# A change to a kernel

A Trainium2 kernel in Tile. Each change is traced through the code before it is run; then its result is given, and at the end why.

## The inputs

From the reference program:

~~~python
D_MODEL = 1024
BATCH = 1
SEQ = 1024
DEPTH = 2
GRID_W = 64
ROPE_THETA = 10000.0
Q_BLOCK = 128
EPS = 1e-6
GQA_HEADS = 8
GQA_KV_HEADS = 2
GQA_GROUP = GQA_HEADS // GQA_KV_HEADS
GQA_HEAD_DIM = D_MODEL // 16
GQA_Q_W = GQA_HEADS * GQA_HEAD_DIM
GQA_KV_W = GQA_KV_HEADS * GQA_HEAD_DIM
MLA_HEADS = 8
MLA_NOPE_DIM = D_MODEL // 16
MLA_ROPE_DIM = D_MODEL // 32
MLA_V_DIM = D_MODEL // 16
MLA_QK_DIM = MLA_NOPE_DIM + MLA_ROPE_DIM
MLA_Q_RANK = (3 * D_MODEL) // 8
MLA_KV_RANK = D_MODEL // 4
MLA_OUT_W = MLA_HEADS * MLA_V_DIM
D_FF = 4 * D_MODEL
SPLIT_SIZES = (GQA_Q_W, GQA_KV_W, GQA_KV_W, MLA_Q_RANK, MLA_KV_RANK, MLA_ROPE_DIM, 2 * D_MODEL)
IN_W = sum(SPLIT_SIZES)
SPLIT_POINTS = [int(v) for v in np.cumsum(SPLIT_SIZES)[:-1]]
kernel_name = "hybrid_gqa_mla_sandwich_encoder"
_drawn_inputs = setup_inputs
def setup_inputs(seed: int = 0) -> dict:
    key = jax.random.key(seed)
    ks = jax.random.split(key, 20)
    f32 = jnp.float32
    def w(k, fan_in, fan_out):
        return jax.random.normal(k, (DEPTH, fan_in, fan_out), f32) * fan_in ** -0.5
    def gain(k, n):
        return 1.0 + 0.05 * jax.random.normal(k, (DEPTH, n), f32)
    return {
        "x": jax.random.normal(ks[0], (BATCH, SEQ, D_MODEL), f32),
        "w_in": w(ks[1], D_MODEL, IN_W),
        "b_gate": 0.1 * jax.random.normal(ks[2], (DEPTH, 2 * D_MODEL), f32),
        "q_norm_g": gain(ks[3], GQA_HEAD_DIM),
        "k_norm_g": gain(ks[4], GQA_HEAD_DIM),
        "q_a_norm_g": gain(ks[5], MLA_Q_RANK),
        "kv_a_norm_g": gain(ks[6], MLA_KV_RANK),
        "w_q_up": w(ks[7], MLA_Q_RANK, MLA_HEADS * MLA_QK_DIM),
        "w_kv_up": w(ks[8], MLA_KV_RANK, MLA_HEADS * (MLA_NOPE_DIM + MLA_V_DIM)),
        "w_branch_a": w(ks[9], GQA_Q_W, D_MODEL),
        "w_branch_b": w(ks[10], MLA_OUT_W, D_MODEL),
        "w_o": w(ks[11], D_MODEL, D_MODEL),
        "w_ffn_up": w(ks[12], D_MODEL, D_FF),
        "w_ffn_down": w(ks[13], D_FF, D_MODEL),
        "pre_mix_g": gain(ks[14], D_MODEL),
        "post_mix_g": gain(ks[15], D_MODEL),
        "pre_ffn_g": gain(ks[16], D_MODEL),
        "post_ffn_g": gain(ks[17], D_MODEL),
    }
def setup_inputs(seed=0):
    import zlib
    import numpy as np
    out = dict(_drawn_inputs(seed))
    spreads = {}
    factors = {'k_norm_g': 2.802, 'q_a_norm_g': 4.168}
    for name, (base, spread) in spreads.items():
        noise = np.random.default_rng([zlib.crc32(name.encode()), seed]).standard_normal(out[name].shape)
        drawn = base * np.exp(spread * noise) if base else spread * noise
        out[name] = __import__('jax').numpy.asarray(drawn.astype(out[name].dtype))
    for name, factor in factors.items():
        out[name] = (out[name] * factor).astype(out[name].dtype)
    return out
~~~

## The kernel

This version passes the check below.

~~~python
import math
from contextlib import ExitStack
import concourse.bass as bass
import concourse.tile as tile
from concourse import mybir
from concourse.masks import make_identity
from concourse._compat import with_exitstack
F16 = mybir.dt.float16
F32 = mybir.dt.float32
I32 = mybir.dt.int32
AF = mybir.ActivationFunctionType
ALU = mybir.AluOpType
AX = mybir.AxisListType
PSUM = bass.MemoryType.PSUM
DRAM = bass.MemoryType.DRAM
EPS = 1e-6
TC_ARGS = dict(schedule_with_timeline_sim=True)
PSC = 16384.0
ENGINES = {mybir.EngineType.PE, mybir.EngineType.DVE, mybir.EngineType.Activation, mybir.EngineType.Pool}
NM = 30
NPT = 6
NP = 4
NST = 2
NW = 4
NG = 4
@with_exitstack
def tile_hybrid_encoder(
    ctx: ExitStack,
    tc: tile.TileContext,
    x, w_in, b_gate, q_norm_g, k_norm_g, q_a_norm_g, kv_a_norm_g,
    w_q_up, w_kv_up, w_branch_a, w_branch_b, w_o, w_ffn_up, w_ffn_down,
    pre_mix_g, post_mix_g, pre_ffn_g, post_ffn_g,
    cos_a, sin_a, cos_b, sin_b,
    out,
):
    nc = tc.nc
    V, S, G, TE, SY = nc.vector, nc.scalar, nc.gpsimd, nc.tensor, nc.sync
    depth = w_in.shape[0]
    D = 1024
    sb = ctx.enter_context(tc.tile_pool(name="sb", bufs=1))
    ps = ctx.enter_context(tc.tile_pool(name="ps", bufs=1, space=PSUM))
    dr = ctx.enter_context(tc.tile_pool(name="dr", bufs=1, space=DRAM))
    cnt = [0]
    def nm(s):
        cnt[0] += 1
        return f"{s}_{cnt[0]}"
    def mt(shape, dt=F16):
        return sb.tile(shape, dt, tag="m", name=nm("m"), bufs=NM)
    def ptt(shape, dt=F16):
        return sb.tile(shape, dt, tag="pt", name=nm("pt"), bufs=NPT)
    def wt(shape, dt=F16):
        return sb.tile(shape, dt, tag="w", name=nm("w"), bufs=NW)
    def wk(shape=(128, 1024), dt=F32):
        return sb.tile(list(shape), dt, tag="p", name=nm("p"), bufs=NP)
    def gt(shape, dt=F32):
        return sb.tile(shape, dt, tag="g", name=nm("g"), bufs=NG)
    def sm(n=1, dt=F32):
        if n <= 4:
            return sb.tile([128, 4], dt, tag="sm", name=nm("sm"), bufs=40)[:, :n]
        return sb.tile([128, 16], dt, tag="sm16", name=nm("sm16"), bufs=8)[:, :n]
    def sc(n=1):
        assert n <= 4
        return sb.tile([128, 4], F32, tag="sc", name=nm("sc"), bufs=16)[:, :n]
    def lay(n):
        return sb.tile([128, 4], F32, tag="lay", name=nm("lay"), bufs=48)[:, :n]
    def psA(cols=1024):
        return ps.tile([128, 1024], F32, tag="A", name=nm("A"), bufs=2)[:, :cols]
    def psB():
        return ps.tile([128, 4, 128], F32, tag="B", name=nm("B"), bufs=2)
    def psC():
        return ps.tile([128, 512], F32, tag="C", name=nm("C"), bufs=1)
    def psD():
        return ps.tile([128, 512], F32, tag="D", name=nm("D"), bufs=1)
    ident = sb.tile([128, 128], F32, tag="ident", name="ident")
    make_identity(nc, ident)
    ones = sb.tile([128, 128], F32, tag="ones", name="ones")
    V.memset(ones, 1.0)
    cosb = sb.tile([128, 8, 32], F32, tag="cosb", name="cosb")
    sinb = sb.tile([128, 8, 32], F32, tag="sinb", name="sinb")
    SY.dma_start(out=cosb, in_=cos_b.rearrange("(b p) d -> p b d", p=128))
    SY.dma_start(out=sinb, in_=sin_b.rearrange("(b p) d -> p b d", p=128))
    def ts(o, i, s1, op0, s2=None, op1=None, e=V):
        if op1 is None:
            e.tensor_scalar(out=o, in0=i, scalar1=s1, scalar2=None, op0=op0)
        else:
            e.tensor_scalar(out=o, in0=i, scalar1=s1, scalar2=s2, op0=op0, op1=op1)
    def tt(o, a, b, op, e=V):
        e.tensor_tensor(out=o, in0=a, in1=b, op=op)
    def mul(o, a, b, e=V):
        tt(o, a, b, ALU.mult, e)
    def sub(o, a, b, e=V):
        tt(o, a, b, ALU.subtract, e)
    def add(o, a, b, e=V):
        tt(o, a, b, ALU.add, e)
    def stt(o, a, s, b, op0, op1):
        V.scalar_tensor_tensor(out=o, in0=a, scalar=s, in1=b, op0=op0, op1=op1)
    def act(o, i, f=AF.Copy, **k):
        S.activation(o, i, f, **k)
    def pow2(b2, n, s, inv):
        t = sm(n, I32)
        ts(t, b2.bitcast(I32), 24, ALU.logical_shift_right)
        if s is not None:
            ts(s.bitcast(I32), t, -8388608.0, ALU.mult, 204.0 * 8388608.0, ALU.add)
        if inv is not None:
            ts(inv.bitcast(I32), t, 8388608.0, ALU.mult, 50.0 * 8388608.0, ALU.add)
    def rsqrt(v, n, scale=None):
        u = sm(n, I32)
        ts(u, v.bitcast(I32), -0.5, ALU.mult, float(0x5F1FFFF9), ALU.add)
        y = u.bitcast(F32)
        def yyv(y):
            h = sm(n)
            if n == 1:
                stt(h, y, v, y, ALU.mult, ALU.mult)
            else:
                mul(h, y, y)
                mul(h, h, v)
            return h
        c, y1 = sm(n), sm(n)
        ts(c, yyv(y), -0.703952253, ALU.mult, 0.703952253 * 2.38924456, ALU.add)
        mul(y1, y, c)
        h = yyv(y1)
        p, y2 = sm(n), sm(n)
        ts(p, h, 0.375, ALU.mult, -1.25, ALU.add)
        if n == 1:
            ts(p, p, h, ALU.mult, 1.875, ALU.add)
        else:
            mul(p, p, h)
            ts(p, p, 1.875, ALU.add)
        if scale is None:
            mul(y2, y1, p)
        else:
            stt(y2, p, scale, y1, ALU.mult, ALU.mult)
        return y2
    def bcast(ap, n):
        return ap.to_broadcast([128, n])
    def wprep_steps(blocks, alloc, res):
        nb = len(blocks)
        fs = lay(nb)
        sts, hs, ls = [], [], []
        for i, b in enumerate(blocks):
            _, nk, n = b.shape
            st = sb.tile([128, 2048], F32, tag="st", name=nm("st"), bufs=NST)
            st = st[:, : nk * n].rearrange("p (k n) -> p k n", n=n)
            SY.dma_start(out=st, in_=b)
            h, lo = alloc([128, nk, n]), alloc([128, nk, n])
            act(h, st, AF.Square, accum_out=fs[:, i : i + 1])
            sts.append(st), hs.append(h), ls.append(lo)
            yield 1
        pd = psB()[:, 0, :]
        for i in range(nb):
            TE.matmul(pd[:, 0:1], ones, fs[:, i : i + 1], start=(i == 0), stop=(i == nb - 1))
        f2, s, inv = lay(1), lay(1), lay(1)
        V.tensor_copy(out=f2, in_=pd[:, 0:1])
        pow2(f2, 1, s, inv)
        res += [hs, ls, inv, f2]
        yield 1
        for st, h, lo in zip(sts, hs, ls):
            act(h, st, AF.Copy, scale=s)
            stt(lo, st, s, h, ALU.mult, ALU.subtract)
            yield 1
    def wprep(blocks, alloc):
        res = []
        for _ in wprep_steps(blocks, alloc, res):
            pass
        return res
    def load_gain(gd, n, alloc=mt):
        g = alloc([128, n], F32)
        SY.dma_start(out=g, in_=gd.unsqueeze(0).broadcast_to([128, n]))
        return g
    def gain_b2(g, n, k):
        m, b = sm(), lay(1)
        V.tensor_reduce(out=m, in_=g, axis=AX.X, op=ALU.max, apply_absolute_value=True)
        mul(b, m, m)
        ts(b, b, float(k), ALU.mult)
        return b
    def transposes(src, n, w=128):
        tp = psB()
        for i in range(n):
            TE.transpose(tp[:w, i, :], src[:, i * w : (i + 1) * w], ident)
        return tp
    def utiles():
        return {(kh, th, hl): mt([128, 4, 512]) for th in range(2) for kh in range(2) for hl in range(2)}
    def rstd(srcs, k):
        n = len(srcs)
        ss, v = sm(n), sm(n)
        for i, src in enumerate(srcs):
            act(gt([128, 1024], F16), src, AF.Square, accum_out=ss[:, i : i + 1])
        ts(v, ss, 1.0 / k, ALU.mult, EPS, ALU.add)
        return rsqrt(v, n)
    def prenorm(tb0, xts, uns, g, su, U):
        n = len(xts)
        rs = sm(n)
        ts(rs, rstd(xts, D), su, ALU.mult)
        for i in range(n):
            tb = tb0 + i
            th, c0 = tb // 4, (tb % 4) * 128
            un = uns[i]
            stt(un, xts[i], rs[:, i : i + 1], g, ALU.mult, ALU.mult)
            for kh in range(2):
                tp = transposes(un[:, kh * 512 : (kh + 1) * 512], 4)
                h = U[kh, th, 0][:, :, c0 : c0 + 128]
                act(h, tp)
                sub(U[kh, th, 1][:, :, c0 : c0 + 128], tp, h)
    def postnorm(tb0, srcs, g, xsrc, xdst, e):
        xts = []
        for i in range(len(srcs)):
            xt = wk()
            SY.dma_start(out=xt, in_=xsrc[(tb0 + i) * 128 : (tb0 + i + 1) * 128, :])
            xts.append(xt)
        r = rstd(srcs, D)
        for i, t in enumerate(srcs):
            stt(t, t, r[:, i : i + 1], g, ALU.mult, ALU.mult)
            add(t, t, xts[i], e)
            SY.dma_start(out=xdst[(tb0 + i) * 128 : (tb0 + i + 1) * 128, :], in_=t)
        return xts
    def kview(w, k0, nk, c0, n):
        return w[k0 * 128 : (k0 + nk) * 128, c0 : c0 + n].rearrange("(k p) n -> p k n", p=128)
    def mm3(o, lh, ll, rh, rl, first, last):
        TE.matmul(o, lh, rh, start=first, stop=False)
        TE.matmul(o, lh, rl, start=False, stop=False)
        TE.matmul(o, ll, rh, start=False, stop=last)
    x1 = [dr.tile([1024, D], F32, tag=f"x1{i}", name=f"x1{i}") for i in range(depth)]
    x2 = [dr.tile([1024, D], F32, tag=f"x2{i}", name=f"x2{i}") for i in range(depth - 1)] + [out]
    gates_d = [dr.tile([16, 128, 1024], F32, tag=f"gd{i}", name=f"gd{i}") for i in range(depth)]
    def mix_weights(l):
        return [wprep([kview(w_in[l], 0, 8, cb * 256, 256)], wt) for cb in range(2)]
    def mixer(l, U, su_inv, b2u, w1, wnext):
        wi = w_in[l]
        g2 = mt([128, 2, 64], F32)
        SY.dma_start(out=g2[:, 0, :], in_=q_norm_g[l].unsqueeze(0).broadcast_to([128, 64]))
        SY.dma_start(out=g2[:, 1, :], in_=k_norm_g[l].unsqueeze(0).broadcast_to([128, 64]))
        cs = mt([128, 2, 8, 64], F32)
        SY.dma_start(out=cs[:, 0], in_=cos_a.rearrange("(b p) d -> p b d", p=128))
        SY.dma_start(out=cs[:, 1], in_=sin_a.rearrange("(b p) d -> p b d", p=128))
        tabs = []
        sqk, iqk = lay(2), lay(2)
        for i in range(2):
            b2 = gain_b2(g2[:, i, :], 64, 64)
            pow2(b2, 1, sqk[:, i : i + 1], iqk[:, i : i + 1])
            ts(g2[:, i, :], g2[:, i, :], sqk[:, i : i + 1], ALU.mult)
            tb_ = mt([128, 2, 8, 64], F32)
            mul(tb_[:, 0], cs[:, 0], g2[:, i, :].unsqueeze(1).to_broadcast([128, 8, 64]))
            o = tb_[:, 1].rearrange("p b (a h d) -> p b a h d", a=2, h=2)
            s_ = cs[:, 1].rearrange("p b (a h d) -> p b a h d", a=2, h=2)
            gg = g2[:, i, :].rearrange("p (a h d) -> p a h d", a=2, h=2)
            for h in range(2):
                mul(o[:, :, :, h, :], s_[:, :, :, h, :], gg[:, :, 1 - h, :].unsqueeze(1).to_broadcast([128, 8, 2, 16]))
            tabs.append(tb_)
        kapA = lay(2)
        mul(kapA[:, 0:1], iqk[:, 0:1], iqk[:, 1:2])
        ts(kapA[:, 1:2], kapA[:, 0:1], -0.125, ALU.mult)
        ts(kapA[:, 0:1], kapA[:, 0:1], 0.125, ALU.mult)
        Q = {}
        KHH = KLL = VA = None
        ivA = lay(1)
        wg = []
        for cb in range(3):
            (wh,), (wl,), winv, f2 = w1[cb]
            if cb == 1:
                wq = wprep([kview(wi, 4 * i, 4, 768, 384) for i in range(2)], ptt)
            elif cb == 2:
                wkv = wprep([kview(wi, 4 * i, 4, 1152, 288) for i in range(2)], mt)
            c = sc()
            mul(c, winv, su_inv)
            nh = 4 if cb < 2 else 2
            n = nh * 64
            tab = tabs[0] if cb < 2 else tabs[1]
            if cb < 2:
                for th in range(2):
                    Q[cb, th] = mt([128, 4, 512])
            else:
                KHH, KLL = mt([128, 2, 1024]), mt([128, 2, 1024])
                VA = mt([128, 2, 8, 128])
                b2, sv, cv = sm(), sc(), sc()
                mul(b2, f2, b2u)
                pow2(b2, 1, sv, ivA)
                mul(cv, c, sv)
            for th in range(2):
                z, b_ = wk([128, 4, n]), wk([128, 4, n])
                for t in range(4):
                    tb, c0 = th * 4 + t, t * 128
                    pa = psA(256)
                    for k in range(8):
                        mm3(pa, U[k // 4, th, 0][:, k % 4, c0 : c0 + 128], U[k // 4, th, 1][:, k % 4, c0 : c0 + 128],
                            wh[:, k, :], wl[:, k, :], k == 0, k == 7)
                    act(z[:, t, :], pa[:, :n], AF.Copy, scale=c)
                    if cb == 2:
                        act(VA[:, 0, tb, :], pa[:, 128:256], AF.Copy, scale=cv)
                        stt(VA[:, 1, tb, :], pa[:, 128:256], cv, VA[:, 0, tb, :], ALU.mult, ALU.subtract)
                hh = 4 * nh
                act(b_, z, AF.Square)
                ss, v = sm(hh), sm(hh)
                V.tensor_reduce(out=ss, in_=b_.rearrange("p t (h d) -> p (t h) d", d=64), axis=AX.X, op=ALU.add)
                ts(v, ss, 1.0 / 64, ALU.mult, EPS, ALU.add)
                r = rsqrt(v, hh)
                q3 = z.rearrange("p t (h d) -> p (t h) d", d=64)
                mul(q3, q3, r.unsqueeze(2).to_broadcast([128, hh, 64]))
                q6 = z.rearrange("p t (h a e d) -> p t h a e d", h=nh, a=2, e=2)
                b6 = b_.rearrange("p t (h a e d) -> p t h a e d", h=nh, a=2, e=2)
                sn = tab[:, 1, th * 4 : th * 4 + 4, :].rearrange("p t (a e d) -> p t a e d", a=2, e=2)
                for a in range(2):
                    for e in range(2):
                        mul(b6[:, :, :, a, e, :], q6[:, :, :, a, 1 - e, :],
                            sn[:, :, a, e, :].unsqueeze(2).to_broadcast([128, 4, nh, 16]))
                q4 = z.rearrange("p t (h d) -> p t h d", d=64)
                b4 = b_.rearrange("p t (h d) -> p t h d", d=64)
                mul(q4, q4, tab[:, 0, th * 4 : th * 4 + 4, :].unsqueeze(2).to_broadcast([128, 4, nh, 64]))
                for t in range(4):
                    tb, c0 = th * 4 + t, t * 128
                    qd = gt([128, nh, 2, 64])
                    add(qd[:, :, 0, :], q4[:, t], b4[:, t])
                    add(qd[:, :, 1, :], q4[:, t], b4[:, t], G)
                    tp = transposes(qd.rearrange("p h e d -> p (h e d)"), nh)
                    if cb < 2:
                        o = Q[cb, th][:, :, c0 : c0 + 128]
                        act(o, tp)
                        sub(o[64:128], tp[64:128], o[64:128])
                    else:
                        o = KHH[:, :, tb * 128 : (tb + 1) * 128]
                        act(o, tp[:, :2, :])
                        sub(KLL[:, :, tb * 128 : (tb + 1) * 128], tp[:, :2, :], o)
            if cb == 0:
                w1.append(wprep([kview(wi, 0, 8, 512, 256)], wt))
            else:
                wg.append(wprep([kview(wi, 0, 8, 1440 + (cb - 1) * 256, 256)], wt))
        gqk = mt([128, 640], F32)
        SY.dma_start(out=gqk[:, :384], in_=q_a_norm_g[l].unsqueeze(0).broadcast_to([128, 384]))
        SY.dma_start(out=gqk[:, 384:], in_=kv_a_norm_g[l].unsqueeze(0).broadcast_to([128, 256]))
        b2cq, b2ck = gain_b2(gqk[:, :384], 384, 384), gain_b2(gqk[:, 384:], 256, 256)
        scq, icq, sck, ick = lay(1), lay(1), lay(1), lay(1)
        pow2(b2cq, 1, scq, icq)
        pow2(b2ck, 1, sck, ick)
        qh, ql, qinv, _ = wq
        kh_, kl_, kinv, f2kr = wkv
        b2kr = lay(1)
        mul(b2kr, f2kr, b2u)
        c2, cs2 = sc(2), sc(2)
        mul(c2[:, 0:1], qinv, su_inv)
        mul(c2[:, 1:2], kinv, su_inv)
        mul(cs2[:, 0:1], c2[:, 0:1], scq)
        mul(cs2[:, 1:2], c2[:, 1:2], sck)
        CQ = {(th, hl): mt([128, 3, 512]) for th in range(2) for hl in range(2)}
        CK = [mt([128, 2, 1024]) for hl in range(2)]
        kro = sb.tile([128, 8, 32], F32, tag="kro", name=nm("kro"))
        for th in range(2):
            cns = []
            ss, v = sm(8), sm(8)
            for t in range(4):
                tb, c0 = th * 4 + t, t * 128
                pa = psA()
                for k in range(8):
                    uh = U[k // 4, th, 0][:, k % 4, c0 : c0 + 128]
                    ul = U[k // 4, th, 1][:, k % 4, c0 : c0 + 128]
                    mm3(pa[:, :384], uh, ul, qh[k // 4][:, k % 4, :], ql[k // 4][:, k % 4, :], k == 0, k == 7)
                    mm3(pa[:, 512:800], uh, ul, kh_[k // 4][:, k % 4, :], kl_[k // 4][:, k % 4, :], k == 0, k == 7)
                cn = wk()
                cns.append(cn)
                act(cn[:, 704:960], pa[:, 512:768], AF.Square, scale=c2[:, 1:2], accum_out=ss[:, 4 + t : 5 + t])
                act(cn[:, :384], pa[:, :384], AF.Square, scale=c2[:, 0:1], accum_out=ss[:, t : t + 1])
                ts(cn[:, :384], pa[:, :384], cs2[:, 0:1], ALU.mult)
                act(cn[:, 384:640], pa[:, 512:768], AF.Copy, scale=cs2[:, 1:2])
                act(cn[:, 640:672], pa[:, 768:800], AF.Copy, scale=c2[:, 1:2])
                rope_b(kro[:, tb, :].unsqueeze(1), cn[:, 640:672].unsqueeze(1), cn[:, 672:704].unsqueeze(1), tb, 1, G)
            ts(v[:, 0:4], ss[:, 0:4], 1.0 / 384, ALU.mult, EPS, ALU.add)
            ts(v[:, 4:8], ss[:, 4:8], 1.0 / 256, ALU.mult, EPS, ALU.add)
            r = rsqrt(v, 8)
            for t in range(4):
                tb, c0 = th * 4 + t, t * 128
                cn = cns[t]
                stt(cn[:, :384], cn[:, :384], r[:, t : t + 1], gqk[:, :384], ALU.mult, ALU.mult)
                stt(cn[:, 384:640], cn[:, 384:640], r[:, 4 + t : 5 + t], gqk[:, 384:], ALU.mult, ALU.mult)
                tp = transposes(cn[:, :384], 3)
                o = CQ[th, 0][:, :, c0 : c0 + 128]
                act(o, tp[:, :3, :])
                sub(CQ[th, 1][:, :, c0 : c0 + 128], tp[:, :3, :], o)
                tp = transposes(cn[:, 384:640], 2)
                o = CK[0][:, :, tb * 128 : (tb + 1) * 128]
                act(o, tp[:, :2, :])
                sub(CK[1][:, :, tb * 128 : (tb + 1) * 128], tp[:, :2, :], o)
        bg = gt([16, 128])
        SY.dma_start(out=bg, in_=b_gate[l].rearrange("(n p) -> n p", p=128))
        pd = psD()
        TE.transpose(pd[:, :16], bg, ident[:16, :16])
        nbg = sb.tile([128, 16], F32, tag="nbg", name=nm("nbg"), bufs=1)
        V.tensor_copy(out=nbg, in_=pd[:, :16])
        gate_pos = [0]
        gate_live = {}
        NGM = 32 * 24
        def gate_matmuls(n):
            for _ in range(n):
                g, i = divmod(gate_pos[0], 24)
                nb, n2, th = g // 4, g // 2 % 2, g % 2
                wh, wl = wg[nb][0][0], wg[nb][1][0]
                if i == 0:
                    gate_live[g] = psD()
                k, v = divmod(i, 3)
                lw = (wh, wh, wl)[v][:, k, n2 * 128 : (n2 + 1) * 128]
                TE.matmul(gate_live[g], lw, U[k // 4, th, (0, 1, 0)[v]][:, k % 4, :], start=(i == 0), stop=(i == 23))
                gate_pos[0] += 1
        gate_scale = {}
        def gate_out(g):
            nb, n, th = g // 4, g // 2, g % 2
            if nb not in gate_scale:
                gate_scale[nb] = lay(1)
                mul(gate_scale[nb], wg[nb][2], su_inv)
            e = gt([128, 512])
            act(e, gate_live.pop(g), AF.Identity, scale=gate_scale[nb], bias=nbg[:, n : n + 1])
            SY.dma_start(out=gates_d[l][n, :, th * 512 : (th + 1) * 512], in_=e)
        def gate_weights(nb):
            wg.append([])
            yield from wprep_steps([kview(wi, 0, 8, 1440 + nb * 256, 256)], wt, wg[nb])
        def qkA(h, qb):
            def f(o):
                st = Q[h // 4, qb // 4][:, h % 4, (qb % 4) * 128 : (qb % 4 + 1) * 128]
                for n in range(2):
                    oo = o[:, n * 512 : (n + 1) * 512]
                    TE.matmul(oo, st, KHH[:, h // 4, n * 512 : (n + 1) * 512], start=True, stop=False)
                    TE.matmul(oo, st, KLL[:, h // 4, n * 512 : (n + 1) * 512], start=False, stop=True)
            return f
        def qkB(pr, i, qb):
            def f(o):
                QK = mla[pr][0]
                q0 = (qb % 4) * 128
                qh_, ql_ = (QK[qb // 4, hl][:, i, q0 : q0 + 128] for hl in range(2))
                for n in range(2):
                    mm3(o[:, n * 512 : (n + 1) * 512], qh_, ql_, QK[n, 0][:, 2 + i, :], QK[n, 1][:, 2 + i, :], True, True)
            return f
        mla, wcache, prep = {}, {}, {}
        def mla_weights():
            w = []
            yield from wprep_steps([kview(w_kv_up[l], 0, 2, 0, 1024)], wt, w)
            (kvh,), (kvl,), kvinv, f2kv = w
            b2, b3 = sm(), sm()
            mul(b2, f2kv, b2ck)
            tt(b3, b2, b2kr, ALU.max)
            sk, ik, sv, iv = lay(1), lay(1), lay(1), lay(1)
            pow2(b3, 1, sk, ik)
            pow2(b2, 1, sv, iv)
            ckv, csk, csv = lay(1), lay(1), lay(1)
            mul(ckv, kvinv, ick)
            mul(csk, ckv, sk)
            mul(csv, ckv, sv)
            wcache["kv"] = (kvh, kvl, sk, ik, csk, csv, iv)
        def mla_qweights(i):
            w = []
            yield from wprep_steps([kview(w_q_up[l], 0, 3, i * 384, 384)], wt, w)
            (h,), (lo,), inv, f2 = w
            b2, s, iq, cq = sm(), lay(1), lay(1), lay(1)
            mul(b2, f2, b2cq)
            pow2(b2, 1, s, iq)
            mul(cq, inv, icq)
            mul(cq, cq, s)
            kap = lay(2)
            mul(kap[:, 0:1], iq, wcache["kv"][3])
            ts(kap[:, 1:2], kap[:, 0:1], -1.0 / math.sqrt(96.0), ALU.mult)
            ts(kap[:, 0:1], kap[:, 0:1], 1.0 / math.sqrt(96.0), ALU.mult)
            wcache["q", i] = (h, lo, cq, kap)
        def prep_mm(pr, tb):
            kvh, kvl = wcache["kv"][:2]
            wqh, wql, _, kap = wcache["q", pr // 2]
            if tb == 0:
                QK = {(th, hl): mt([96, 4, 512]) for th in range(2) for hl in range(2)}
                mla[pr] = (QK, mt([128, 2, 8, 128]), kap)
            qc, th, c0 = (pr % 2) * 192, tb // 4, (tb % 4) * 128
            pd = psD()
            for k in range(3):
                mm3(pd[:, :192], CQ[th, 0][:, k, c0 : c0 + 128], CQ[th, 1][:, k, c0 : c0 + 128],
                    wqh[:, k, qc : qc + 192], wql[:, k, qc : qc + 192], k == 0, k == 2)
            for k in range(2):
                mm3(pd[:, 192:448], CK[0][:, k, tb * 128 : (tb + 1) * 128], CK[1][:, k, tb * 128 : (tb + 1) * 128],
                    kvh[:, k, pr * 256 : (pr + 1) * 256], kvl[:, k, pr * 256 : (pr + 1) * 256], k == 0, k == 1)
            prep[pr, tb] = pd
        def prep_evac(pr, tb):
            _, _, sk, _, csk, csv, _ = wcache["kv"]
            cq = wcache["q", pr // 2][2]
            VB = mla[pr][1]
            pd = prep[pr, tb]
            w2 = gt([128, 512])
            qk = w2[:, :384].rearrange("p (i d) -> p i d", d=96)
            act(qk[:, 0:2, :], pd[:, :192].rearrange("p (i d) -> p i d", d=96), AF.Copy, scale=cq)
            kv = pd[:, 192:448].rearrange("p (i d) -> p i d", d=128)
            act(qk[:, 2:4, 0:64], kv[:, :, 0:64], AF.Copy, scale=csk)
            vh = VB[:, 0, tb, :].rearrange("p (i d) -> p i d", d=64)
            act(vh, kv[:, :, 64:128], AF.Copy, scale=csv)
            stt(VB[:, 1, tb, :].rearrange("p (i d) -> p i d", d=64), kv[:, :, 64:128], csv, vh,
                ALU.mult, ALU.subtract)
            for i in range(2):
                ts(qk[:, 2 + i, 64:96], kro[:, tb, :], sk, ALU.mult, 1.0, ALU.mult, G)
            tmp = w2[:, 384:448].rearrange("p (i d) -> p i d", d=32)
            rope_b(qk[:, 0:2, 64:96], qk[:, 0:2, 64:96], tmp, tb, 2, G)
            prep[pr, tb] = qk
        def prep_trans(pr, tb):
            qk = prep.pop((pr, tb))
            QK = mla[pr][0]
            th, c0 = tb // 4, (tb % 4) * 128
            tp = psB()
            for i in range(4):
                TE.transpose(tp[:96, i, :], qk[:, i, :], ident)
            o = QK[th, 0][:, :, c0 : c0 + 128]
            act(o, tp[:96])
            sub(QK[th, 1][:, :, c0 : c0 + 128], tp[:96], o)
        YA = [[mt([128, 2, 1024]) for hl in range(2)] for i in range(2)]
        YB = []
        NU = 128
        def unit(u):
            pr, q2, i, j = u // 16 % 4, u // 4 % 4, u // 2 % 2, u % 2
            if u < 64:
                return qkA(2 * pr + i, 2 * q2 + j), kapA, VA, (pr // 2) * 64, YA, pr, q2, i, j
            return qkB(pr, i, 2 * q2 + j), mla[pr][2], mla[pr][1], i * 64, YB, pr, q2, i, j
        units, live, PTs, av, pend = [], {}, {}, [], []
        def scores(u):
            units.append(unit(u))
            pa = psA()
            units[u][0](pa)
            live[u] = pa
        def bias(u):
            nb = sm()
            V.tensor_scalar(out=gt([128, 1024], F16), in0=live[u], scalar1=units[u][1][:, 1:2], scalar2=None,
                            op0=ALU.mult, op1=ALU.min, accum_out=nb)
            live[u] = (live[u], nb)
        def expo(u):
            pa, nb = live[u]
            P, su = wk(), sm()
            act(P, pa, AF.Exp, scale=units[u][1][:, 0:1], bias=nb, accum_out=su)
            live[u] = (P, su)
        def norm(u):
            P, su = live[u]
            r = sm()
            V.reciprocal(out=r, in_=su)
            ts(P, P, r, ALU.mult, 1.0, ALU.mult, G)
            live[u] = P
        def trans(u):
            P = live.pop(u)
            g, i, j = u // 4, units[u][7], units[u][8]
            if j == 0:
                PTs[g, i] = [ptt([128, 8, 256]) for hl in range(2)]
            ph, pl = PTs[g, i]
            tps = [transposes(P[:, hf * 512 : (hf + 1) * 512], 4) for hf in range(2)]
            for hf in range(2):
                act(ph[:, hf * 4 : hf * 4 + 4, j * 128 : (j + 1) * 128], tps[hf], AF.Copy, scale=PSC)
            def low():
                for hf in range(2):
                    stt(pl[:, hf * 4 : hf * 4 + 4, j * 128 : (j + 1) * 128], tps[hf], PSC,
                        ph[:, hf * 4 : hf * 4 + 4, j * 128 : (j + 1) * 128], ALU.mult, ALU.subtract)
            return low
        def av_part(g, part, pc):
            for c in range(part * 4, part * 4 + 4):
                for v, p in ((0, 0), (0, 1), (1, 0)):
                    for i in range(2):
                        VT, vc = units[g * 4 + 2 * i][2:4]
                        TE.matmul(pc[64 * i : 64 * i + 64, :256], VT[:, v, c, vc : vc + 64], PTs[g, i][p][:, c, :],
                                  start=(c == 0 and v == 0 and p == 0), stop=(c == 7 and v == 1))
            if part == 1:
                pend.append((g, pc))
        def av_out(g, pc):
            Y, pr, q2 = units[g * 4][4:7]
            o = Y[pr // 2][0][:, pr % 2, q2 * 256 : (q2 + 1) * 256]
            act(o, pc[:, :256], AF.Copy, scale=1.0 / PSC)
            stt(Y[pr // 2][1][:, pr % 2, q2 * 256 : (q2 + 1) * 256], pc[:, :256], 1.0 / PSC, o,
                ALU.mult, ALU.subtract)
        GS, TS = 47, 3
        preps = {}
        for pr, s0 in ((0, 53), (1, 66), (2, 82), (3, 98)):
            for tb in range(8):
                preps[s0 + tb] = (pr, tb)
        wtasks = {43: mla_weights, 48: lambda: mla_qweights(0), 76: lambda: mla_qweights(1), 107: wnext}
        for nb in range(2, 8):
            wtasks[(nb - 1) * 96 * GS // NGM + 1] = lambda nb=nb: gate_weights(nb)
        running = []
        with tc.manual_schedule(engines=ENGINES):
            scores(0)
            for s_ in range(NU + TS + 2):
                want = min(NGM, NGM * (s_ + 1) // GS) - gate_pos[0]
                left = 24 - gate_pos[0] % 24
                ended = None
                if 0 < left <= want:
                    ended = gate_pos[0] // 24
                    gate_matmuls(left)
                    want -= left
                low = trans(s_ - TS) if 0 <= s_ - TS < NU else None
                if s_ < NU:
                    bias(s_)
                if 0 <= s_ - 1 < NU:
                    norm(s_ - 1)
                if low:
                    low()
                if ended is not None:
                    gate_out(ended)
                while pend:
                    av_out(*pend.pop())
                if s_ - 1 in preps:
                    prep_evac(*preps[s_ - 1])
                if s_ < NU:
                    expo(s_)
                if s_ + 1 < NU:
                    scores(s_ + 1)
                if s_ - 2 in preps:
                    prep_trans(*preps[s_ - 2])
                if s_ == 63:
                    YB += [[mt([128, 2, 1024]) for hl in range(2)] for i in range(2)]
                if av:
                    av_part(*av.pop(0))
                if low and (s_ - TS) % 4 == 3:
                    pc = psC()
                    av += [((s_ - TS) // 4, part, pc) for part in range(2)]
                gate_matmuls(want)
                if s_ in preps:
                    prep_mm(*preps[s_])
                if s_ in wtasks:
                    running.append(wtasks[s_]())
                if running and next(running[0], 0) == 0:
                    running.pop(0)
            while pend:
                av_out(*pend.pop())
            for r in running:
                for _ in r:
                    pass
        return YA, ivA, YB, wcache["kv"][6]
    def rope_b(o, r, tmp, tb, nh, e_=V):
        rr = r.rearrange("p h (a e d) -> p h a e d", a=2, e=2)
        tr = tmp.rearrange("p h (a e d) -> p h a e d", a=2, e=2)
        sn = sinb[:, tb, :].rearrange("p (a e d) -> p a e d", a=2, e=2)
        for a in range(2):
            for e in range(2):
                mul(tr[:, :, a, e, :], rr[:, :, a, 1 - e, :],
                    sn[:, a, e, :].unsqueeze(1).to_broadcast([128, nh, 8]), e_)
        mul(o, r, cosb[:, tb, :].unsqueeze(1).to_broadcast([128, nh, 32]), e_)
        add(o, o, tmp, e_)
    def mid_weights(l, hold):
        ws, wo = [[], []], [[]]
        hold["mid"] = (ws, wo)
        for i, w in enumerate((w_branch_a, w_branch_b)):
            yield from wprep_steps([kview(w[l], 2 * i, 2, 0, 1024) for i in range(2)], mt, ws[i])
        yield from wo_weights(l, 0, wo[0])
    def wo_weights(l, n, res):
        return wprep_steps([kview(w_o[l], 4 * i, 4, n * 512, 512) for i in range(2)], (wt, ptt)[n], res)
    def branches(l, YA, ivA, YB, ivB, mw):
        wo = mw[1]
        wo.append([])
        for _ in wo_weights(l, 1, wo[1]):
            pass
        ws = []
        for (h, lo, inv, _), iv in zip(mw[0], (ivA, ivB)):
            c = lay(1)
            mul(c, inv, iv)
            ws.append((h, lo, c))
        res = []
        for th in range(2):
            mf = [mt([128, 2, 512], F32) for _ in range(4)]
            ms = sm(8)
            for n in range(8):
                gab = wk([128, 2, 512])
                for i in range(2):
                    SY.dma_start(out=gab[:, i, :], in_=gates_d[l][i * 8 + n, :, th * 512 : (th + 1) * 512])
                act(gab, gab, AF.Sigmoid)
                pa = psA()
                for i, Y in ((0, YA), (1, YB)):
                    wh, wl, c = ws[i]
                    for k in range(4):
                        mm3(pa[:, i * 512 : (i + 1) * 512],
                            wh[k // 2][:, k % 2, n * 128 : (n + 1) * 128], wl[k // 2][:, k % 2, n * 128 : (n + 1) * 128],
                            Y[k // 2][0][:, k % 2, th * 512 : (th + 1) * 512],
                            Y[k // 2][1][:, k % 2, th * 512 : (th + 1) * 512], k == 0, k == 3)
                for i in range(2):
                    stt(gab[:, i, :], pa[:, i * 512 : (i + 1) * 512], ws[i][2], gab[:, i, :], ALU.mult, ALU.mult)
                o = mf[n // 2][:, n % 2, :]
                add(o, gab[:, 0, :], gab[:, 1, :])
                act(gab[:, 0, :], o, AF.Square, accum_out=ms[:, n : n + 1])
            f1 = sm()
            V.tensor_reduce(out=f1, in_=ms, axis=AX.X, op=ALU.add)
            pd = psB()[:, 0, :]
            TE.matmul(pd[:, 0:1], ones, f1, start=True, stop=True)
            b2, s, inv = sm(), lay(1), lay(1)
            V.tensor_copy(out=b2, in_=pd[:, 0:1])
            pow2(b2, 1, s, inv)
            M = {(kh, hl): mt([128, 4, 512]) for kh in range(2) for hl in range(2)}
            for n in range(8):
                o = mf[n // 2][:, n % 2, :]
                h = M[n // 4, 0][:, n % 4, :]
                act(h, o, AF.Copy, scale=s)
                stt(M[n // 4, 1][:, n % 4, :], o, s, h, ALU.mult, ALU.subtract)
            res.append((M, inv))
        return res, wo
    def out_proj(l, res, wo, g_post, xsrc, g_pre, su, U):
        for tb in range(8):
            M, minv = res[tb // 4]
            c0 = (tb % 4) * 128
            pa = psA()
            mo = wk()
            c = sm(2)
            for n in range(2):
                h, lo, winv, _ = wo[n]
                for k in range(8):
                    mh, ml = M[k // 4, 0][:, k % 4, c0 : c0 + 128], M[k // 4, 1][:, k % 4, c0 : c0 + 128]
                    mm3(pa[:, n * 512 : (n + 1) * 512], mh, ml, h[k // 4][:, k % 4, :], lo[k // 4][:, k % 4, :],
                        k == 0, k == 7)
            for n in range(2):
                mul(c[:, n : n + 1], minv, wo[n][2])
                act(mo[:, n * 512 : (n + 1) * 512], pa[:, n * 512 : (n + 1) * 512], AF.Copy, scale=c[:, n : n + 1])
            uns = postnorm(tb, [mo], g_post, xsrc, x1[l], V)
            prenorm(tb, [mo], uns, g_pre, su, U)
    def up_weights(l, ch, b, alloc):
        return wprep([kview(w_ffn_up[l], 0, 8, ch * 512 + b * 256, 256)], alloc)
    def down_weights(l, ch):
        return wprep([kview(w_ffn_down[l], ch * 4 + 2 * i, 2, 0, 1024) for i in range(2)], ptt)
    def ffn(l, U, su_inv, wup0, wnext, tail):
        NCH = 8
        acc = [None] * 8
        st = {}
        wup, wdn = {0: wup0, 1: [up_weights(l, 1, b, wt) for b in range(2)]}, {}
        wdn[0] = down_weights(l, 0)
        def up(ch):
            hf, hs = [], lay(4)
            wu = wup.pop(ch)
            for b in range(2):
                (wh,), (wl,), winv, _ = wu[b]
                c = sc()
                mul(c, winv, su_inv)
                for f in range(2):
                    pa = psA()
                    for ths in ((0,), (1,)) if ch == 0 else ((0, 1),):
                        for k in range(8):
                            for (a, r) in ((0, 0), (0, 1), (1, 0)):
                                lw = (wh, wl)[a][:, k, f * 128 : (f + 1) * 128]
                                for th in ths:
                                    TE.matmul(pa[:, th * 512 : (th + 1) * 512], lw, U[k // 4, th, r][:, k % 4, :],
                                              start=(k == 0 and a == 0 and r == 0), stop=(k == 7 and a == 1))
                    h = mt([128, 1024], F32)
                    act(h, pa, AF.Relu, scale=c)
                    act(h, h, AF.Square, accum_out=hs[:, b * 2 + f : b * 2 + f + 1])
                    hf.append(h)
                if 0 < ch < NCH - 1:
                    wup.setdefault(ch + 1, []).append(up_weights(l, ch + 1, b, wt))
            h2 = sm(4)
            mul(h2, hs, hs)
            f1, b2, s, inv = sm(), sm(), lay(1), lay(1)
            V.tensor_reduce(out=f1, in_=h2, axis=AX.X, op=ALU.add)
            pd = psB()[:, 0, :]
            TE.matmul(pd[:, 0:1], ones, f1, start=True, stop=True)
            V.tensor_copy(out=b2, in_=pd[:, 0:1])
            pow2(b2, 1, s, inv)
            HT = [[mt([128, 2, 1024]) for hl in range(2)] for i in range(2)]
            for i in range(4):
                o = HT[i // 2][0][:, i % 2, :]
                act(o, hf[i], AF.Copy, scale=s)
                stt(HT[i // 2][1][:, i % 2, :], hf[i], s, o, ALU.mult, ALU.subtract)
            st[ch] = (HT, inv)
        def down(ch):
            HT, hinv = st.pop(ch)
            wh, wl, winv, _ = wdn.pop(ch)
            if ch == NCH - 1:
                wnext()
            c = sc()
            mul(c, winv, hinv)
            for tb in range(8):
                pa = psA()
                for k in range(4):
                    hh, hl = (HT[k // 2][e][:, k % 2, tb * 128 : (tb + 1) * 128] for e in range(2))
                    for (a, r) in ((hh, wh), (hh, wl), (hl, wh)):
                        for n in range(2):
                            TE.matmul(pa[:, n * 512 : (n + 1) * 512], a, r[k // 2][:, k % 2, n * 512 : (n + 1) * 512],
                                      start=(k == 0 and a is hh and r is wh), stop=(k == 3 and a is hl))
                if ch == 0:
                    acc[tb] = mt([128, 1024], F32)
                    ts(acc[tb], pa, c, ALU.mult)
                else:
                    stt(acc[tb], pa, c, acc[tb], ALU.mult, ALU.add)
                if ch == NCH - 1 and tb % 2:
                    tail(tb - 1, acc[tb - 1 : tb + 1])
            if ch < NCH - 1:
                wdn[ch + 1] = down_weights(l, ch + 1)
        up(0)
        for ch in range(1, NCH):
            up(ch)
            down(ch - 1)
        down(NCH - 1)
    def gain_scale(gd):
        g = load_gain(gd, D)
        b2 = gain_b2(g, D, D)
        s, inv = lay(1), lay(1)
        pow2(b2, 1, s, inv)
        return g, b2, s, inv
    g, b2u, su, su_inv = gain_scale(pre_mix_g[0])
    U = utiles()
    w1 = None
    for t4 in range(2):
        xts = []
        for tb in range(t4 * 4, t4 * 4 + 4):
            xt = wk()
            SY.dma_start(out=xt, in_=x[0, tb * 128 : (tb + 1) * 128, :])
            xts.append(xt)
        if w1 is None:
            w1 = mix_weights(0)
        prenorm(t4 * 4, xts, xts, g, su, U)
    xcur = x[0]
    for l in range(depth):
        hold = {}
        def mid(l=l, hold=hold):
            return mid_weights(l, hold)
        YA, ivA, YB, ivB = mixer(l, U, su_inv, b2u, w1, mid)
        res, wo = branches(l, YA, ivA, YB, ivB, hold["mid"])
        gp, _, sf, sf_inv = gain_scale(pre_ffn_g[l])
        gm = load_gain(post_mix_g[l], D)
        Uf = utiles()
        wup0 = [up_weights(l, 0, b, mt) for b in range(2)]
        out_proj(l, res, wo, gm, xcur, gp, sf, Uf)
        last = l == depth - 1
        nxt = {}
        def ffn_next(l=l, last=last, hold=hold, nxt=nxt):
            hold["gpost"] = load_gain(post_ffn_g[l], D)
            if not last:
                hold["w1"] = mix_weights(l + 1)
                hold["gain"] = gain_scale(pre_mix_g[l + 1])
                nxt.update(utiles())
        def tail(tb, a, l=l, last=last, hold=hold, nxt=nxt):
            uns = postnorm(tb, a, hold["gpost"], x1[l], x2[l], G if tb < 6 else V)
            if not last:
                prenorm(tb, a, uns, hold["gain"][0], hold["gain"][2], nxt)
        ffn(l, Uf, sf_inv, wup0, ffn_next, tail)
        if not last:
            U, w1 = nxt, hold["w1"]
            _, b2u, su, su_inv = hold["gain"]
        xcur = x2[l]
_INS = ['x', 'w_in', 'b_gate', 'q_norm_g', 'k_norm_g', 'q_a_norm_g', 'kv_a_norm_g',
        'w_q_up', 'w_kv_up', 'w_branch_a', 'w_branch_b', 'w_o', 'w_ffn_up', 'w_ffn_down',
        'pre_mix_g', 'post_mix_g', 'pre_ffn_g', 'post_ffn_g']
def _rope_tables(seq, rot, grid_w=64, theta=10000.0):
    import numpy as np
    rows = seq // grid_w
    row = np.repeat(np.arange(rows, dtype=np.float32), grid_w)
    col = np.tile(np.arange(grid_w, dtype=np.float32), rows)
    half = rot // 2
    inv = np.float32(theta) ** (-np.arange(0, half, 2, dtype=np.float32) / np.float32(half))
    ar = row[:, None] * inv[None, :].astype(np.float32)
    ac = col[:, None] * inv[None, :].astype(np.float32)
    ang = np.concatenate([ar, ar, ac, ac], axis=-1).astype(np.float32)
    sign = np.concatenate([-np.ones(half // 2), np.ones(half // 2)] * 2).astype(np.float32)
    return np.cos(ang).astype(np.float32), (np.sin(ang) * sign).astype(np.float32)
def kernel(**inputs):
    import numpy as _np
    import concourse.bacc as _bacc
    import concourse.tile as _tile
    from concourse import mybir as _mybir
    from concourse.bass_utils import run_bass_kernel_spmd as _run
    nc = _bacc.Bacc("TRN2", target_bir_lowering=False, num_devices=1)
    arrays, args = {}, []
    def put(name, a):
        arrays[f"in_{name}_dram"] = a
        args.append(nc.dram_tensor(f"in_{name}_dram", a.shape, _mybir.dt.from_np(a.dtype), kind="ExternalInput").ap())
    for name in _INS:
        put(name, _np.ascontiguousarray(inputs[name]))
    ca, sa = _rope_tables(1024, 64)
    cb, sb_ = _rope_tables(1024, 32)
    for name, a in (("cos_a", ca), ("sin_a", sa), ("cos_b", cb), ("sin_b", sb_)):
        put(name, a)
    o = nc.dram_tensor("out_0_dram", (1024, 1024), _mybir.dt.float32, kind="ExternalOutput").ap()
    with _tile.TileContext(nc, **TC_ARGS) as tc:
        tile_hybrid_encoder(tc, *args, o)
    r = _run(nc, [arrays], core_ids=[0])
    return _np.asarray(r.results[0]["out_0_dram"]).reshape(1, 1024, 1024)
~~~

## The check

Each version is built for the chip and then run in the instruction-level simulator with its race detector on. The run must end, and the outputs must be finite and agree with the reference within bounds. A version can fail by a data race, a semaphore race, a deadlock, NaN or inf, wrong values, a read of memory that it has not written, or a refusal by the build. The simulator fills memory that was never written with NaN and refuses most reads of bytes that still belong to an earlier tile. Tile gives a tile its slot at its first write; tiles of one tag take their slots in the order in which the code first writes them, while other ready work may be reordered; a deadlock over slots is found when the kernel is built.

## Change 1, to the kernel above

~~~diff
--- before.py
+++ after.py
@@ -133,9 +133,11 @@
         return y2
     def bcast(ap, n):
         return ap.to_broadcast([128, n])
-    def wprep_steps(blocks, alloc, res):
+    def wprep_steps(blocks, alloc, res, cut=1):
         nb = len(blocks)
-        fs = lay(nb)
+        def piece(nk, j):
+            return slice(nk * j // cut, nk * (j + 1) // cut)
+        fs = lay(nb * cut)
         sts, hs, ls = [], [], []
         for i, b in enumerate(blocks):
             _, nk, n = b.shape
@@ -143,21 +145,28 @@
             st = st[:, : nk * n].rearrange("p (k n) -> p k n", n=n)
             SY.dma_start(out=st, in_=b)
             h, lo = alloc([128, nk, n]), alloc([128, nk, n])
-            act(h, st, AF.Square, accum_out=fs[:, i : i + 1])
             sts.append(st), hs.append(h), ls.append(lo)
-            yield 1
+            for j in range(cut):
+                p = piece(nk, j)
+                act(h[:, p], st[:, p], AF.Square, accum_out=fs[:, i * cut + j : i * cut + j + 1])
+                yield 1
         pd = psB()[:, 0, :]
-        for i in range(nb):
-            TE.matmul(pd[:, 0:1], ones, fs[:, i : i + 1], start=(i == 0), stop=(i == nb - 1))
+        for i in range(nb * cut):
+            TE.matmul(pd[:, 0:1], ones, fs[:, i : i + 1], start=(i == 0), stop=(i == nb * cut - 1))
         f2, s, inv = lay(1), lay(1), lay(1)
         V.tensor_copy(out=f2, in_=pd[:, 0:1])
         pow2(f2, 1, s, inv)
         res += [hs, ls, inv, f2]
         yield 1
         for st, h, lo in zip(sts, hs, ls):
-            act(h, st, AF.Copy, scale=s)
-            stt(lo, st, s, h, ALU.mult, ALU.subtract)
-            yield 1
+            for j in range(cut):
+                p = piece(st.shape[1], j)
+                if cut > 1:
+                    ts(h[:, p], st[:, p], s, ALU.mult, 1.0, ALU.mult, G)
+                else:
+                    act(h[:, p], st[:, p], AF.Copy, scale=s)
+                stt(lo[:, p], st[:, p], s, h[:, p], ALU.mult, ALU.subtract)
+                yield 1
     def wprep(blocks, alloc):
         res = []
         for _ in wprep_steps(blocks, alloc, res):
@@ -558,12 +567,12 @@
             act(o, pc[:, :256], AF.Copy, scale=1.0 / PSC)
             stt(Y[pr // 2][1][:, pr % 2, q2 * 256 : (q2 + 1) * 256], pc[:, :256], 1.0 / PSC, o,
                 ALU.mult, ALU.subtract)
-        GS, TS = 47, 3
+        GS, TS, WN = 47, 3, 100
         preps = {}
         for pr, s0 in ((0, 53), (1, 66), (2, 82), (3, 98)):
             for tb in range(8):
                 preps[s0 + tb] = (pr, tb)
-        wtasks = {43: mla_weights, 48: lambda: mla_qweights(0), 76: lambda: mla_qweights(1), 107: wnext}
+        wtasks = {43: mla_weights, 48: lambda: mla_qweights(0), 76: lambda: mla_qweights(1), }
         for nb in range(2, 8):
             wtasks[(nb - 1) * 96 * GS // NGM + 1] = lambda nb=nb: gate_weights(nb)
         running = []
@@ -577,25 +586,23 @@
                     ended = gate_pos[0] // 24
                     gate_matmuls(left)
                     want -= left
-                low = trans(s_ - TS) if 0 <= s_ - TS < NU else None
+                if ended is not None:
+                    gate_out(ended)
                 if s_ < NU:
                     bias(s_)
+                if s_ - 1 in preps:
+                    prep_evac(*preps[s_ - 1])
+                low = trans(s_ - TS) if 0 <= s_ - TS < NU else None
+                if low:
+                    low()
                 if 0 <= s_ - 1 < NU:
                     norm(s_ - 1)
-                if low:
-                    low()
-                if ended is not None:
-                    gate_out(ended)
                 while pend:
                     av_out(*pend.pop())
-                if s_ - 1 in preps:
-                    prep_evac(*preps[s_ - 1])
                 if s_ < NU:
                     expo(s_)
                 if s_ + 1 < NU:
                     scores(s_ + 1)
-                if s_ - 2 in preps:
-                    prep_trans(*preps[s_ - 2])
                 if s_ == 63:
                     YB += [[mt([128, 2, 1024]) for hl in range(2)] for i in range(2)]
                 if av:
@@ -603,13 +610,18 @@
                 if low and (s_ - TS) % 4 == 3:
                     pc = psC()
                     av += [((s_ - TS) // 4, part, pc) for part in range(2)]
+                if s_ - 2 in preps:
+                    prep_trans(*preps[s_ - 2])
                 gate_matmuls(want)
                 if s_ in preps:
                     prep_mm(*preps[s_])
                 if s_ in wtasks:
                     running.append(wtasks[s_]())
-                if running and next(running[0], 0) == 0:
-                    running.pop(0)
+                if s_ == WN:
+                    running += wnext()
+                for r in running[:2]:
+                    if next(r, 0) == 0:
+                        running.remove(r)
             while pend:
                 av_out(*pend.pop())
             for r in running:
@@ -629,11 +641,10 @@
     def mid_weights(l, hold):
         ws, wo = [[], []], [[]]
         hold["mid"] = (ws, wo)
-        for i, w in enumerate((w_branch_a, w_branch_b)):
-            yield from wprep_steps([kview(w[l], 2 * i, 2, 0, 1024) for i in range(2)], mt, ws[i])
-        yield from wo_weights(l, 0, wo[0])
+        return [wprep_steps([kview(w[l], 2 * i, 2, 0, 1024) for i in range(2)], mt, ws[j], 2)
+                for j, w in enumerate((w_branch_a, w_branch_b))] + [wo_weights(l, 0, wo[0])]
     def wo_weights(l, n, res):
-        return wprep_steps([kview(w_o[l], 4 * i, 4, n * 512, 512) for i in range(2)], (wt, ptt)[n], res)
+        return wprep_steps([kview(w_o[l], 4 * i, 4, n * 512, 512) for i in range(2)], (wt, ptt)[n], res, 2 - n)
     def branches(l, YA, ivA, YB, ivB, mw):
         wo = mw[1]
         wo.append([])
~~~

### Trace

1. The diff, hunk by hunk.
- `wprep_steps(..., cut=1)`: splits each block along `nk` into `cut` pieces. `fs` grows to `lay(nb * cut)`. There is one Square and one yield per piece, `nb * cut` matmuls into one column of a "B" tile, and for `cut > 1` the high half moves from ACT to `ts(..., G)`.
- `GS, TS, WN = 47, 3, 100`: drops the 107 entry from `wtasks`.
- Loop body: moves `gate_out`, `prep_evac`, `trans`, `low`, `norm` and `prep_trans`. This changes the order on PE, DVE, ACT and Pool, with PSUM tags B and D involved.
- Task stepping: `running += wnext()` at step 100, then `for r in running[:2]` advances two generators per step instead of one. Tags touched: "st" (2 slots), "m", "w", "lay", "sm", "B".
- `mid_weights`: returns a list of three generators instead of being one. The branch weights and `w_o` half 0 get `cut` 2.
- `wo_weights`: passes `2 - n`, so 2 for n=0 and 1 for n=1.

2. Widths and slices. For the branch weights nb=2, cut=2, so `lay(4)` is the whole `[128, 4]` tile. Column `i * cut + j` runs over 0,1,2,3, each written by one Square before the matmul that reads it. With nk=2, `piece(2,0)` is 0:1 and `piece(2,1)` is 1:2. For `w_o` nk=4, giving 0:2 and 2:4. With cut=1, `piece` is 0:nk and column `i`, as before. `h` and `lo` are fully covered by the pieces.

3. Is the new Pool instruction legal? `ts(h[:, p], st[:, p], s, ALU.mult, 1.0, ALU.mult, G)` has an SBUF fp32 input, a `[128,1]` SBUF scalar and an SBUF fp16 output. GpSimd has no PSUM access, and nothing here is in PSUM: `st` comes from `sb`, and `s` from `lay`. `norm` already issues the same two-op form on Pool. The `stt` on DVE that reads `h[:, p]` is a tracked cross-engine dependency through tiles.

4. The moved loop lines. At step s, `gate_out(ended)` follows `gate_matmuls(left)`, which emits the last matmul of that group; the next group's `psD()` comes later, in `gate_matmuls(want)`. `prep_evac` for s-1 reads the `psD` tile written by `prep_mm` at s-1, and the next `prep_mm` sits at the end of step s. Gates end by step 46 (GS=47) and the first prep is at 53, so these two users of the single D slot do not overlap. `prep_trans` for s-2 reads the `qk` that `prep_evac` stored at s-1.

5. Tag B after the move. In a step `trans` takes two B tiles, with `act` and `low()` reading them; `low()` is now issued right after. `prep_trans` then takes a third B tile, whose slot is freed by readers already earlier in ACT and DVE order. `norm(s-1)` moving behind `low()` affects only Pool and the DVE reciprocal, and `trans(s-3)` uses a `P` normalised at step s-2. No cycle appears there.

6. How many generators are live before step 100? Gate tasks start at `(nb-1)*4512//768 + 1`: nb=2 gives 6, nb=3 gives 12, nb=7 gives 36. Each has one block and cut 1, so its yields are Square, norm and split: three steps plus an ending call. Starts at 43 (`mla_weights`), 48 and 76 have one block too. None overlaps the next, since spacings are at least 5 steps and each lasts four calls. At most one "st" tile is held, so this section is sound; the list is empty when step 100 arrives.

7. Step 100. `running += wnext()` calls `mid`, which returns [A (branch_a), B (branch_b), C (w_o)]. Then `running[:2]` is A and B, both advanced every step. Question: can two generators with two blocks each share `bufs=NST`, with `NST = 2`?

Each generator allocates and writes `st` for its block 0, then its block 1, and keeps both in `sts` until the closing `zip` loop.
- Step 100: A loads A0, Square piece 0. B loads B0, Square piece 0. Both st slots are taken.
- Step 101: A Squares A0 piece 1; B Squares B0 piece 1.
- Step 102: A resumes with i=1, allocating A1 and issuing `SY.dma_start(out=st, in_=b)`. This is the third first write in tag "st". B likewise issues B1.
- Step 103: second pieces of A1 and B1.
- Step 104: A's matmuls over `fs` columns 0..3, `pow2`, giving `s`. B the same.
- Step 105: A's first split: `ts(h[:, p], st[:, p], s, ...)` and `stt(lo[:, p], st[:, p], s, ...)`, the next reads of A0.

8. Does anything free a slot before A1 needs it? A0 has readers at 105 and 106, the splits. They need `s`, which needs `pow2(f2, ...)`, which needs the matmul on `fs[:, 2:3]` and `fs[:, 3:4]`, written by Squares of A1. So A1's DMA waits for A0's release, A0's release waits for the splits, and the splits wait for A1's DMA.

The other slot belongs to B0. Its last reads are B's splits, which need B's `s`, hence the Squares of B1. B1 is first written after A1 in the same tag, so it waits for a slot as well. Both slots are held by tiles whose release depends on a later tile of the same tag. Reordering other ready work cannot break this, since the edges are data and slot edges.

9. Could the pool be larger elsewhere? `NST = 2` is not in the diff, and the only "st" allocation is `bufs=NST`. In the version before, the single generator was walked alone: A0 and A1 used the two slots, A's splits released them, and only then `yield from` reached B0. That serialisation is what the list with `running[:2]` removes. Shrinking a piece through `cut` does not shrink the tile, which stays `[128, 2048]`.

10. Remaining places. The drain `for r in running` finishes generators in turn, but the loop runs to step 132, long after step 102. `branches` reads `hold["mid"]`, which `mid_weights` sets when called at step 100, so the names exist. `wo_weights(l, 1, ...)` with cut 1 matches the earlier form.

11. Weighing. The one fault found is a slot cycle in tag "st", reached at step 102 of layer 0. It is independent of timing and occurs on every schedule. Slot deadlocks are found while the kernel is built, so the expected outcome is a deadlock report before any simulation. Races and values are not reached.

Verdict before the run: it deadlocks (chance of passing: 3 in 100).

### Result

The version deadlocked.

~~~text
DeadlockException: Deadlock detected!
Tile st_1615_8671 (needed by I-8672, InstDMACopy from kernel.py::146) is waiting for a slot of tag 'st' of pool 'sb' (bufs=2); all of that tag's slots are held by st_1583_8521, st_1587_8527.
Tile B_1632_8750 (needed by I-8751, InstMatmult from kernel.py::507) is waiting for a slot of tag 'B' of pool 'ps' (bufs=2); all of that tag's slots are held by B_1626_8699, B_1627_8704.
If the tiles on a line above must be live at the same time, raise bufs= for their tag or give some of them another tag.
  line 868, in kernel: with _tile.TileContext(nc, **TC_ARGS) as tc:
~~~

## Trying a fix

Steps 7 and 8 of the trace found it: st_1583 and st_1587 are A0 and B0, and st_1615, the load at line 146, is A1. Tile B_1632 belongs to `prep_trans` at step 103, stuck behind A1's Square on ACT.

~~~diff
--- before.py
+++ after.py
@@ -620,7 +620,7 @@
                 if s_ == WN:
                     running += wnext()
-                for r in running[:2]:
-                    if next(r, 0) == 0:
-                        running.remove(r)
+                for _ in range(2):
+                    if running and next(running[0], 0) == 0:
+                        running.pop(0)
             while pend:
                 av_out(*pend.pop())
~~~

Two advances per step stay, but only the head generator moves, so its two blocks own both "st" slots until its splits. A takes steps 100 to 104, B 105 to 109, the "w" user 110 to 114, after the last `prep_mm` at 105. Tag "m" peaks near 28 of 30. Gate weights also advance twice, yet start only after their slots' last use. The remaining risk is an ordering fault in the moved lines, hidden so far. Chance of passing: 88 in 100.

The patched version passed the check.

The run confirms that keeping the two branch generators apart removes the deadlock, and that no further fault stops the check; the patched version was not run on a chip. "stuck behind A1's Square on ACT" was a likely reading, since the message names no such Square. The patch cures the fault. It gives up overlapping two generators, and single-block tasks now advance twice a step. No other printed place needs mending.

## Why change 1 failed

The rule: a generator that keeps each block's `st` in `sts` until its last block has been summed must be able to hold all its blocks' slots at once, and with `NST = 2` one two-block generator takes the whole tag. This comes from `wprep_steps`, where the scale `s` needs the Squares of every block and the splits need `s`. Before the change, `yield from` in `mid_weights` and the single advanced head of `running` kept a second generator from starting early.

On a chip. The build stops while the instructions are being ordered, so no program exists and nothing reaches a chip.

The trace in hindsight. The forecast was right, by the right cause. Steps 7 and 8 decided it, and both hold.

Step 5 took up tag B alone and found no cycle there. The message's B line reads most likely as a consequence of the stall in tag "st": the patched version leaves tag B and the moved lines as they were, and it passed. The same run bears out step 10 on the list that `mid_weights` returns.

To carry over. When generators that once ran one after another are advanced together, add up the slots each holds at its widest point for every shared tag; if each keeps early tiles until a later one of the same tag is read, a `bufs` below that sum can deadlock them. Cover the sum, give some of the tiles another tag, or let one generator finish before the next starts.
